# A change to a kernel

A Trainium2 kernel in raw Bass. Each change is traced through the code before it is run; then its result is given, and at the end why.

## The inputs

From the reference program:

~~~python
D_MODEL = 1024
BATCH = 1
SEQ = 256
DEPTH = 2
N_MIXERS = 2
N_CONV_LAYERS = (DEPTH + 1) // 2
N_ATTN_LAYERS = DEPTH // 2
D_FF = 2816
CONV_WIDTH = 31
DIFF_HEAD_DIM = 64
N_DIFF_HEADS = D_MODEL // (2 * DIFF_HEAD_DIM)
Q_BLOCK = 128
EPS = 1e-6
kernel_name = "hybrid_conformer_conv_diff_attn_macaron"
_drawn_inputs = setup_inputs
def setup_inputs(seed: int = 0) -> dict:
    key = jax.random.key(seed)
    ks = jax.random.split(key, 24)
    D, F, W, H, d = D_MODEL, D_FF, CONV_WIDTH, N_DIFF_HEADS, DIFF_HEAD_DIM
    NC, NA = N_CONV_LAYERS, N_ATTN_LAYERS
    nrm = lambda k, shape, s: jax.random.normal(k, shape, jnp.float32) * s
    gain = lambda k, shape: 1.0 + nrm(k, shape, 0.02)
    return {
        "x": nrm(ks[0], (BATCH, SEQ, D), 1.0),
        "ffn_norm": gain(ks[1], (DEPTH, 2, D)),
        "ffn_w_in": nrm(ks[2], (DEPTH, 2, D, 2 * F), D ** -0.5),
        "ffn_w_out": nrm(ks[3], (DEPTH, 2, F, D), F ** -0.5),
        "mix_norm": gain(ks[4], (DEPTH, D)),
        "conv_w_in": nrm(ks[5], (NC, D, 2 * D), D ** -0.5),
        "conv_b_in": nrm(ks[6], (NC, 2 * D), 0.02),
        "conv_dw": nrm(ks[7], (NC, W, D), W ** -0.5),
        "conv_dw_b": nrm(ks[8], (NC, D), 0.02),
        "conv_ln_g": gain(ks[9], (NC, D)),
        "conv_ln_b": nrm(ks[10], (NC, D), 0.02),
        "conv_w_out": nrm(ks[11], (NC, D, D), D ** -0.5),
        "conv_b_out": nrm(ks[12], (NC, D), 0.02),
        "attn_w_qkv": nrm(ks[13], (NA, D, 3 * D), D ** -0.5),
        "attn_q_norm": gain(ks[14], (NA, d)),
        "attn_k_norm": gain(ks[15], (NA, d)),
        "attn_lq1": nrm(ks[16], (NA, d), 0.1),
        "attn_lk1": nrm(ks[17], (NA, d), 0.1),
        "attn_lq2": nrm(ks[18], (NA, d), 0.1),
        "attn_lk2": nrm(ks[19], (NA, d), 0.1),
        "attn_subln_g": gain(ks[20], (NA, 2 * d)),
        "attn_w_out": nrm(ks[21], (NA, D, D), D ** -0.5),
    }
def setup_inputs(seed=0):
    import zlib
    import numpy as np
    out = dict(_drawn_inputs(seed))
    spreads = {}
    factors = {'ffn_norm': 3.373,
     'mix_norm': 2.917,
     'conv_b_in': 3.73,
     'conv_ln_g': 3.484,
     'conv_ln_b': 3.742,
     'attn_q_norm': 7.459,
     'attn_k_norm': 7.827,
     'attn_subln_g': 6.488}
    for name, (base, spread) in spreads.items():
        noise = np.random.default_rng([zlib.crc32(name.encode()), seed]).standard_normal(out[name].shape)
        drawn = base * np.exp(spread * noise) if base else spread * noise
        out[name] = __import__('jax').numpy.asarray(drawn.astype(out[name].dtype))
    for name, factor in factors.items():
        out[name] = (out[name] * factor).astype(out[name].dtype)
    return out
~~~

## The kernel

This version passes the check below. Parts that the changes do not touch are left out, as marked.

~~~python
import math
from contextlib import ExitStack
import numpy as np
import concourse.bass as bass
from concourse import mybir
ALU = mybir.AluOpType
ACT = mybir.ActivationFunctionType
F32 = mybir.dt.float32
F32R = mybir.dt.float32r
AX_X = mybir.AxisListType.X
P = 128
D = 1024
T = 256
TT = T // P
KT = D // P
F = 2816
W = 31
PAD = W - 1
# ... lines 19 to 25 left out
CH = 256
FCH = F // CH
BANK = 512
UNIT = 2048
HALF = UNIT // 2
# ... lines 31 to 43 stand in the diff
UNIT0, CHUNK0, OUT0, FFN0 = [], [], [], []
_u = _c = _o = _f = 0
# ... lines 46 to 55 left out
CONV, ATTN = 1, 4
# ... lines 57 to 59 left out
POWER_AT = {key: n for n, key in enumerate(POWERS)}
GROUP = 4
# ... lines 62 to 70 stand in the diff
        def sem(name):
            return ctx.enter_context(nc.semaphore(name))
# ... lines 73 to 76 left out
        xg = sb("xg", [P, TT, D])
# ... lines 78 to 80 left out
        h_hi = sb("h_hi", [P, 2, 2, T], F32R)
        h_lo = sb("h_lo", [P, 2, 2, T], F32R)
# ... lines 83 to 85 left out
        ident = consts[:, 0:P]
        dist = consts[:, P:3 * P]
        ss = sb("ss", [P, 6, TT, 2])
# ... lines 89 to 95 stand in the diff
        pg = ctx.enter_context(nc.psum_tensor("pg", [P, 2, BANK], F32))
        pt = ctx.enter_context(nc.psum_tensor("pt", [P, 2, BANK], F32))
        at = 0
        ab = mix[:, at:at + TT * BANK].rearrange("p (t n) -> p t n", t=TT)
        at += TT * BANK
# ... lines 101 to 131 stand in the diff
        qT = mix[:, at:at + H * T].rearrange("p (h n) -> p h n", h=H)
        at += H * T
# ... lines 134 to 137 left out
        sc = mix[:, at:at + 2 * 2 * T].rearrange("p (s c n) -> p s c n", s=2, c=2)
        at += 2 * 2 * T
# ... lines 140 to 147 stand in the diff
        lam4 = small[:, 4:4 + 4 * DH].rearrange("p (a d) -> p a d", a=4)
        lsum = small[:, 260:262]
# ... lines 150 to 180 left out
        h_hi_done = sem("h_hi_done")
        h_lo_done = sem("h_lo_done")
# ... lines 183 to 196 stand in the diff
        sig_done = sem("sig_done")
        ab_done = sem("ab_done")
        u_turned = sem("u_turned")
        pad_zero = sem("pad_zero")
        u_placed = sem("u_placed")
        tap_done = sem("tap_done")
        c_turned = sem("c_turned")
        ln_b_set = sem("ln_b_set")
        ln_done = [sem(f"ln_done{t}") for t in range(TT)]
# ... lines 206 to 226 left out
        on_done = sem("on_done")
        on_turned = sem("on_turned")
# ... lines 229 to 244 stand in the diff
                return ffn_w_in[layer, which].rearrange("(k p) n -> p k n", p=P), F
            if kind == "conv":
                return conv_w_in[0].rearrange("(k p) n -> p k n", p=P), D
            return attn_w_qkv[0].rearrange("(k p) n -> p k n", p=P), None
        def w_out_source(s):
            kind, layer, which, _ = STAGES[s]
# ... lines 251 to 253 left out
        def _(sp):
# ... lines 255 to 257 left out
            def load_first(s, n, c, part, i=0):
                slot_free(n, i)
                src, apart = w_in_source(s)
                dst = raw[n % RAW][:].rearrange("p (k n) -> p k n", k=4)
                rows = slice(4 * part, 4 * part + 4)
                for g in range(2):
                    if apart is not None:
                        sp.dma_start(dst[:, :, g * CH:(g + 1) * CH],
                                     src[:, rows, bass.ds(c * CH + g * apart, CH)]).then_inc(raw_ready[n % RAW], 16)
                    else:
                        two = slice(4 * part + 2 * g, 4 * part + 2 * g + 2)
                        sp.dma_start(dst[:, 2 * g:2 * g + 2, :],
                                     src[:, two, bass.ds(QKV_CHUNKS[c] * BANK, BANK)]).then_inc(raw_ready[n % RAW], 16)
            def load_second(s, n, c, i=0):
                slot_free(n, i)
                src = w_out_source(s)
                dst = raw[n % RAW][:].rearrange("p (k n) -> p k n", k=2)
                for g in range(2):
                    sp.dma_start(dst[:, g:g + 1, :], src[:, bass.ds(c * 2 + g, 1), :]).then_inc(raw_ready[n % RAW], 16)
# ... lines 277 to 300 left out
            for half in range(2):
                for t in range(TT):
                    sp.wait_ge(x_ready, 4 * 5 + 2 * half + t + 1)
                    sp.dma_start(out[0, t * P:(t + 1) * P, half * BANK:(half + 1) * BANK],
                                 xs[:, t, half * BANK:(half + 1) * BANK]).then_inc(out_stored, 16)
            sp.wait_ge(out_stored, 16 * 4)
        @block.gpsimd
        def _(pool):
# ... lines 309 to 321 stand in the diff
                src, dst = {"turn": lambda: (msq[:, a, :], rstd[:, a, :]), "ln": lambda: (ln_v, ln_r),
                            "qk": lambda: (grp[:, t, :], grr[:, t, :]), "out": lambda: (grp[:, t, 0:GROUP], grr[:, t, 0:GROUP])}[kind]()
                if kind == "turn" and a == CONV:
                    for half in range(2):
                        pool.wait_ge(turned, 4 * CONV + 2 * half + 2)
# ... lines 327 to 329 left out
                pool.wait_ge(mean_done, n + 1)
                nc.gpsimd.tensor_tensor(dst, src, exponent[:, 0:src.shape[-1]], ALU.pow).then_inc(power_done, 1)
# ... lines 332 to 353 stand in the diff
                        for c in range(2):
                            for b, v in enumerate((attn_q_norm, attn_k_norm)):
                                pool.dma_start(gq[c * DH:(c + 1) * DH, b:b + 1],
                                               v[0].rearrange("(d a) -> d a", a=1)).then_inc(at_loaded, 16)
                        pool.dma_start(gs, attn_subln_g[0].rearrange("(d a) -> d a", a=1)).then_inc(at_loaded, 16)
# ... lines 359 to 361 left out
        def _(pe):
            def unit_ready(n, i=0):
                pe.wait_ge(lo_done, 2 * (n + 1) + i * 2 * RING)
            def products(dst, stat_hi, stat_lo, moves, first, last, begins, ends=None):
# ... lines 366 to 371 left out
                for j, (m_hi, _) in enumerate(moves):
                    mm = pe.matmul(dst[j], stat_lo, m_hi, start=False, stop=last)
                    if ends is not None:
                        mm.then_inc(ends, 1)
            def first_unit(n, part, banks, hooks={}, i=0, norm=None):
                if n:
                    unit_ready(n, i)
                else:
                    pe.wait_ge(lo_done, 1)
                hi, lo = w_hi[n % RING], w_lo[n % RING]
                pieces = [(k, t) for k in range(4) for t in range(TT)]
                if norm is not None:
                    pieces.sort(key=lambda piece: piece[1])
                for j, (k, t) in enumerate(pieces):
                    if j in hooks:
                        hooks[j]()
                    if norm is not None and k == 0:
                        pe.wait_ge(a_lo_done, 4 * norm + 2 * part + t + 1)
                    if n == 0 and j == 2:
                        unit_ready(n)
                    kt = 4 * part + k
                    cols = slice(k * BANK, (k + 1) * BANK)
                    tok = slice(t * P, (t + 1) * P)
                    end = kt == KT - 1
                    products([banks[t]], a_hi[:, kt, tok], a_lo[:, kt, tok], [(hi[:, cols], lo[:, cols])],
                             kt == 0, end, j == 0, chunk_done if end else None)
            def second_unit(s, n, left, first, last, hooks={}, i=0, by_tile=False):
                unit_ready(n, i)
                hi, lo = w_hi[n % RING], w_lo[n % RING]
                def part(k, t, halves, end, begins):
# ... lines 402 to 422 left out
            def turn(r, half, t):
                pe.wait_ge(xg_ready, 4 * r + 2 * half + t + 1)
                if half:
                    pe.wait_ge(a_lo_done, 4 * r + t + 1)
                for k in range(4):
# ... lines 428 to 442 stand in the diff
                banks0 = [acc[:, 2 * t, :] for t in range(TT)]
                def turn_hidden(c, i=0):
# ... lines 445 to 449 left out
                    mm.then_inc(hid_turned, 1)
                def hidden_ready(c, i=0):
# ... lines 452 to 458 stand in the diff
                    n = u + 2 + 3 * (c - 1)
                    first_unit(n, 0, banks, {4: lambda: turn_hidden(c - 1, 0)} if first else {}, i)
# ... lines 461 to 472 left out
            def conv(s):
                u, c0 = UNIT0[s], CHUNK0[s]
                chunks = STAGES[s][3]
# ... lines 476 to 482 stand in the diff
                                              hid[:, t, k * P:(k + 1) * P], ident)
                    mm.then_inc(u_turned, 1)
                for c in range(chunks):
                    banks = [(acc if c % 2 else pg)[:, t, :] for t in range(TT)]
                    if c >= 2:
                        pe.wait_ge(chunk_out, 2 * (c0 + c - 1))
                    if c == 0:
                        enter(s, banks)
# ... lines 491 to 533 stand in the diff
                    second_unit(s, u + 2 * chunks + w, a_left(w), w == 0, w == KT // 2 - 1)
            def attn(s):
# ... lines 536 to 644 left out
        def _(act):
# ... lines 646 to 652 left out
            def tick(n, i=0, mid=None):
                if n + AHEAD < UNITS:
                    round_half(n + AHEAD, 0, i)
                if mid is not None:
                    mid()
                if n + AHEAD < UNITS:
                    round_half(n + AHEAD, 1, i)
            def turn(r, half, t):
                act.wait_ge(turned, 4 * r + 2 * half + t + 1)
                nc.scalar.copy(a_hi[:, 4 * half:4 * half + 4, t * P:(t + 1) * P],
                               pt[:, t, :].rearrange("p (k n) -> p k n", k=4)).then_inc(a_hi_done, 1)
# ... lines 664 to 672 left out
            def enter(s):
                n = UNIT0[s] + AHEAD
                for half in range(2):
                    for t in range(TT):
                        turn(s, half, t)
                    for t in range(TT):
                        square(s, half, t)
                    round_half(n, half)
            def ffn(s):
                f, u, c0 = FFN0[s], UNIT0[s], CHUNK0[s]
                def gate(c, i=0):
                    for t in range(TT):
                        act.wait_ge(chunk_done, 2 * (c0 + c) + t + 1 + i * 4)
                        src = pg[:, t, 0:CH] if c else acc[:, 2 * t, 0:CH]
                        nc.scalar.activation(sil[:, t, :], src, ACT.Silu,
                                             scale=rstd[:, s, t:t + 1]).then_inc(silu_done, 1)
                def hidden(c, i=0):
                    act.wait_ge(hid_turned, FCH * f + c + 1 + i * 2)
                    nc.scalar.copy(h_hi[:, c % 2, :, :].rearrange("p k n -> p (k n)"), pt[:, 0, :]).then_inc(h_hi_done, 1)
# ... lines 692 to 707 left out
                if s:
                    tick(u + 1)
# ... lines 710 to 719 stand in the diff
                    n = u + 2 + 3 * (c - 1)
                    if not skip_first:
# ... lines 722 to 735 left out
            def conv(s):
                u, c0 = UNIT0[s], CHUNK0[s]
# ... lines 738 to 765 stand in the diff
                        tick(u + 2 * c, 0, lambda: place(c - 1))
# ... lines 767 to 788 stand in the diff
                tick(u + 2 * chunks)
                for w in range(1, 4):
                    tick(u + 2 * chunks + w)
            def attn(s):
                u, c0 = UNIT0[s], CHUNK0[s]
                def take(c):
                    for t in range(TT):
                        act.wait_ge(chunk_done, 2 * (c0 + c) + t + 1)
                        src = acc[:, 2 + t, :] if c % 2 else pg[:, t, :]
                        if c not in Q_OR_K:
                            nc.scalar.activation(vv[:, t, (c // 3) * BANK:(c // 3 + 1) * BANK], src, ACT.Copy,
                                                 scale=rstd[:, s, t:t + 1]).then_inc(qkv_out, 1)
                            continue
                        m = Q_OR_K.index(c)
                        if m and t == 0:
                            act.wait_ge(q_turned, TT * m)
                        nc.scalar.activation(xg[:, 0, t * BANK:(t + 1) * BANK], src, ACT.Copy,
                                             scale=rstd[:, s, t:t + 1])
                        nc.scalar.activation(xg[:, 1, t * BANK:(t + 1) * BANK], src, ACT.Square,
                                             scale=rstd[:, s, t:t + 1]).then_inc(qkv_out, 1)
                def place_q(m):
                    dst, a = (qT, 0) if m % 2 == 0 else (kT, 1)
                    if m == 0:
                        act.wait_ge(at_loaded, 16 * 9)
                    for t in range(TT):
                        act.wait_ge(q_turned, 2 * m + t + 1)
                        nc.scalar.activation(dst[:, GROUP * (m // 2):GROUP * (m // 2 + 1), t * P:(t + 1) * P],
                                             pt[:, t, :].rearrange("p (k n) -> p k n", k=4), ACT.Copy,
                                             scale=gq[:, a:a + 1]).then_inc(q_placed, 1)
                def set_bias(h):
                    if h >= 2:
                        act.wait_ge(mx_done, 2 * h - 2)
                    nc.scalar.activation(bias[:, h % 2, :], dist, ACT.Copy, scale=-2.0 ** (-8.0 * (h + 1) / H)).then_inc(bias_set, 1)
# ... lines 822 to 828 left out
                def place_p(n):
# ... lines 830 to 833 left out
                    nc.scalar.copy(aT[:, n % 2, :, :].rearrange("p b n -> p (b n)")[:, 0:keys],
                                   pt[:, 0, 0:keys]).then_inc(p_placed, 1)
# ... lines 836 to 929 left out
        def _(dve):
            links = [0]
            def link(ins):
                links[0] += 1
                ins.then_inc(step, 1)
                dve.wait_ge(step, links[0])
# ... lines 936 to 942 left out
            def tick(n, i=0, mid=None):
                if n + AHEAD < UNITS:
                    rest_half(n + AHEAD, 0, i)
                if mid is not None:
                    mid()
                if n + AHEAD < UNITS:
                    rest_half(n + AHEAD, 1, i)
# ... lines 950 to 972 left out
            def enter(s, scale):
                if s == 0:
                    for half in range(2):
                        for t in range(TT):
                            times_gain(s, half, t)
                    for t in range(TT):
                        turn_rest(s, 0, t)
                    for n in range(3):
                        rest_half(n, 0)
                        rest_half(n, 1)
                    for t in range(TT):
                        turn_rest(s, 1, t)
                    token_factors(s)
                    rest_half(3, 0)
                    rest_half(3, 1)
                    tick(UNIT0[s])
                    return
                n = UNIT0[s] + AHEAD
                for t in range(TT):
                    update(s, 0, t, scale)
                    times_gain(s, 0, t)
                for t in range(TT):
                    update(s, 1, t, scale)
                    turn_rest(s, 0, t)
                    times_gain(s, 1, t)
                rest_half(n, 0)
                for t in range(TT):
                    turn_rest(s, 1, t)
                token_factors(s)
                rest_half(n, 1)
            def ffn(s):
                f, u, c0 = FFN0[s], UNIT0[s], CHUNK0[s]
                def gated(c, i=0):
                    for t in range(TT):
                        dve.wait_ge(silu_done, 2 * (FCH * f + c) + t + 1 + i * 4)
                        src = pg[:, t, CH:2 * CH] if c else acc[:, 2 * t, CH:2 * CH]
                        nc.vector.scalar_tensor_tensor(out=hid[:, t, :], in0=src,
                                                       scalar=rstd[:, s, t:t + 1], in1=sil[:, t, :],
                                                       op0=ALU.mult, op1=ALU.mult).then_inc(chunk_out, 1)
                def hidden(c, i=0):
                    dve.wait_ge(h_hi_done, FCH * f + c + 1 + i * 2)
                    nc.vector.tensor_tensor(h_lo[:, c % 2, :, :].rearrange("p k n -> p (k n)"), pt[:, 0, :],
                                            h_hi[:, c % 2, :, :].rearrange("p k n -> p (k n)").bitcast(F32),
                                            ALU.subtract).then_inc(h_lo_done, 1)
                if s:
                    tick(u + 1)
# ... lines 1019 to 1026 stand in the diff
                    n = u + 2 + 3 * (c - 1)
                    if not skip_first:
# ... lines 1029 to 1042 left out
            def conv(s):
                u, c0 = UNIT0[s], CHUNK0[s]
                chunks = STAGES[s][3]
                def glu(c):
                    src = acc if c % 2 else pg
                    dve.wait_ge(bin_loaded[c * CH // BANK], 16)
                    for t in range(TT):
                        dve.wait_ge(chunk_done, 2 * (c0 + c) + t + 1)
                        nc.vector.scalar_tensor_tensor(
                            out=ab[:, t, :].rearrange("p (g n) -> p g n", g=2),
                            in0=src[:, t, :].rearrange("p (g n) -> p g n", g=2),
                            scalar=rstd[:, s, t:t + 1], in1=b_in[:, :, c * CH:(c + 1) * CH],
                            op0=ALU.mult, op1=ALU.add).then_inc(ab_done, 1)
# ... lines 1056 to 1120 stand in the diff
                    mm = nc.vector.tensor_tensor(xs[:, t, :], xs[:, t, :], b_out, ALU.add)
                link(mm)
                for w in range(1, 4):
                    tick(u + 2 * chunks + w)
            def attn(s):
# ... lines 1126 to 1136 left out
                def norm(scaled, t, n, power, done):
# ... lines 1138 to 1140 left out
                    nc.vector.tensor_tensor(groups(scaled, t, n), groups(scaled, t, n), factors, ALU.mult).then_inc(done, 1)
                def mean_squares(t, n, under):
                    g = grp[:, t, 0:BANK // n]
                    link(nc.vector.reduce_sum(g, groups(halves(1), t, n), AX_X))
                    nc.vector.tensor_scalar(g, g, under / n, under * EPS, ALU.mult, ALU.add).then_inc(mean_done, 1)
# ... lines 1146 to 1239 left out
            for s, (kind, _, _, _) in enumerate(STAGES):
                enter(s, 0.5 if s and STAGES[s - 1][0] == "ffn" else 1.0)
                {"ffn": ffn, "conv": conv, "attn": attn}[kind](s)
# ... lines 1243 to 1255 stand in the diff
        arrays[f"in_{name}"] = a
        args.append(nc.dram_tensor(f"in_{name}", a.shape, mybir.dt.from_np(a.dtype), kind="ExternalInput").ap())
    away = np.arange(P)[:, None] + P - np.arange(2 * P)[None, :]
# ... lines 1259 to 1264 stand in the diff
~~~

## The check

Each version is built for the chip and then run in the instruction-level simulator with its race detector on. The run must end, and the outputs must be finite and agree with the reference within bounds. A version can fail by a data race, a semaphore race, a deadlock, NaN or inf, wrong values, a read of memory that it has not written, or a refusal by the build. The simulator fills memory that was never written with NaN and refuses most reads of bytes that still belong to an earlier tile.

## Change 1, to the kernel above

~~~diff
--- before.py
+++ after.py
@@ -31,13 +31,16 @@
 RAW = 3
 RING = 6
 AHEAD = 4
-MIX = 7600
-VK = 4
-PK = KT - VK
-SLOTS = 3
-DIAGS = 2 * SLOTS
+MIX = 7552
+VK = 3
 ROWS = W + 3
-HEAD, STEP, TAIL = 3, 2 * SLOTS, 4
+PC = 64
+GROUPS = (D - VK * P) // PC
+SHIFTS = 16
+LAG = SHIFTS - 1
+HALVES = 2 * GROUPS
+HALF_COLS = SHIFTS * PC
+DIAG_RING = 4
 STAGES = [("ffn", 0, 0, FCH), ("conv", 0, 0, 2 * D // BANK), ("ffn", 0, 1, FCH),
           ("ffn", 1, 0, FCH), ("attn", 1, 0, 3 * D // BANK), ("ffn", 1, 1, FCH)]
 SECOND = {"ffn": FCH, "conv": KT // 2, "attn": KT // 2}
@@ -62,9 +65,11 @@
 QKV_CHUNKS = [0, 2, 4, 1, 3, 5]
 Q_OR_K = [0, 1, 3, 4]
 STEPS = H * TT
-def trunk(nc, x, ffn_norm, ffn_w_in, ffn_w_out, mix_norm, conv_w_in, conv_b_in, conv_dw, conv_dw_b,
-          conv_ln_g, conv_ln_b, conv_w_out, conv_b_out, attn_w_qkv, attn_q_norm, attn_k_norm,
-          attn_lq1, attn_lk1, attn_lq2, attn_lk2, attn_subln_g, attn_w_out, shape_consts, out):
+EARLY = 4
+TAPS_DONE = [VK * W - EARLY - 2, VK * W - EARLY - 1, VK * W]
+def trunk(nc, x, ffn_norm, ffn_w_in, ffn_w_out, mix_norm, conv_w_in, conv_b_in, conv_w_out, conv_b_out,
+          attn_w_qkv, attn_q_norm, attn_k_norm, attn_lq1, attn_lk1, attn_lq2, attn_lk2, attn_subln_g,
+          attn_w_out, shape_consts, conv_table, conv_diags, out):
     with ExitStack() as ctx:
         def sb(name, shape, dt=F32):
             return ctx.enter_context(nc.sbuf_tensor(name, shape, dt))
@@ -89,7 +94,7 @@
         rstd = sb("rstd", [P, 6, TT])
         msq = sb("msq", [P, 6, TT])
         exponent = sb("exponent", [P, 8])
-        more_diags = sb("more_diags", [P, 2, DIAGS - 3, P], F32R)
+        diags = sb("diags", [P, DIAG_RING, HALF_COLS])
         mix = sb("mix", [P, MIX])
         junk = mix[:, 0:2 * BANK].rearrange("p (t n) -> p t n", t=TT)
         acc = ctx.enter_context(nc.psum_tensor("acc", [P, 4, BANK], F32))
@@ -101,31 +106,26 @@
         sg = sil
         up = mix[:, at:at + VK * (PAD + T)].rearrange("p (k n) -> p k n", k=VK)
         at += VK * (PAD + T)
+        up2 = mix[:, at:at + GROUPS * (LAG + P)].rearrange("p (g n) -> p g n", g=GROUPS)
+        at += GROUPS * (LAG + P)
         cv = mix[:, at:at + KT * T].rearrange("p (k n) -> p k n", k=KT)
         at += KT * T
-        rows = cv[:].rearrange("p k n -> p (k n)")[0:ROWS, 0:D]
+        cv2 = cv[:, VK:KT, :].rearrange("p k (h n) -> p (k h) n", h=2)
+        table = mix[:, at:at + KT * ROWS + GROUPS]
         chan = mix[:, at:at + KT * ROWS].rearrange("p (k w) -> p k w", k=KT)
         at += KT * ROWS
-        tap_hi = mix[:, at:at + PK * W].rearrange("p (k w) -> p k w", k=PK).bitcast(F32R)
-        at += PK * W
-        tap_lo = mix[:, at:at + PK * W].rearrange("p (k w) -> p k w", k=PK)
-        at += PK * W
+        group_b = mix[:, at:at + GROUPS]
+        at += GROUPS
         b_out = mix[:, at:at + D]
         at += D
-        bn = mix[:, at:at + 24].rearrange("p (t a s) -> p t a s", t=TT, a=2)
-        at += 24
-        mv = mix[:, at:at + 4].rearrange("p (t a) -> p t a", t=TT)
+        bn = mix[:, at:at + 48].rearrange("p (t a s) -> p t a s", t=2, a=4)
+        at += 48
+        mv = mix[:, at:at + 4].rearrange("p (t a) -> p t a", t=2)
         at += 4
-        ln_v, ln_r, ln_b = mix[:, at:at + 2], mix[:, at + 2:at + 4], mix[:, at + 4:at + 5]
-        at += 5
+        ln_v, ln_r, ln_b = mix[:, at:at + 2], mix[:, at + 2:at + 4], mix[:, at + 4:at + 6]
+        at += 6
         warm = mix[:, at:at + 1]
         at += 1
-        in_h = [h[:].rearrange("p a k n -> p (a k n)") for h in (h_hi, h_lo)]
-        up_hi, up_lo = (h[:, 0:2 * (PAD + T)].rearrange("p (k n) -> p k n", k=2) for h in in_h)
-        def diag(part, d):
-            slot, here = d % DIAGS, 3
-            first = 2 * (PAD + T) + slot * P
-            return in_h[part][:, first:first + P] if slot < here else more_diags[:, part, slot - here, :]
         assert at <= MIX
         b_in = xg
         at = 0
@@ -140,8 +140,8 @@
         aT = hs[:, 0, :, :].rearrange("p t (b n) -> p t b n", n=P)
         bias = hs[:, 1, :, :]
         o_sb = gain[:, 0, :].rearrange("p (t n) -> p t n", t=TT)
-        small = mix[:, at:at + 400]
-        at += 400
+        small = mix[:, at:at + 384]
+        at += 384
         assert at <= MIX
         gq = small[:, 0:2]
         gs = small[:, 2:3]
@@ -183,14 +183,9 @@
         acc_done = sem("acc_done")
         out_stored = sem("out_stored")
         step = sem("step")
-        rows_loaded = sem("rows_loaded")
-        rows_turned = sem("rows_turned")
-        chan_set = sem("chan_set")
-        tap_lo_set = sem("tap_lo_set")
+        table_loaded = sem("table_loaded")
         b_out_loaded = sem("b_out_loaded")
-        up_lo_set = sem("up_lo_set")
-        diag_hi_set = sem("diag_hi_set")
-        diag_lo_set = sem("diag_lo_set")
+        diag_loaded = [sem(f"diag_loaded{i}") for i in range(DIAG_RING)]
         diag_used = sem("diag_used")
         cv_taken = sem("cv_taken")
         bin_loaded = [sem("bin_loaded0"), sem("bin_loaded1")]
@@ -229,16 +224,10 @@
         o_hi_done = sem("o_hi_done")
         o_lo_done = sem("o_lo_done")
         block = ctx.enter_context(nc.Block())
-        def over_taps(engine, pair, do, after_head=None):
-            for j in range(HEAD):
-                do(pair * W + j, j, 0)
-            if after_head is not None:
-                after_head()
-            with engine.Fori(0, (W - HEAD - TAIL) // STEP) as i:
-                for j in range(HEAD, HEAD + STEP):
-                    do(pair * W + j, i * STEP + j, i)
-            for j in range(W - TAIL, W):
-                do(pair * W + j, j, 0)
+        def sums(g):
+            return acc[:, 2 + g % 2, 0:P]
+        def by_parity(j):
+            return (pg, pt)[j // 2][:, j % 2, :].rearrange("p (i n) -> p i n", i=2)
         def w_in_source(s):
             kind, layer, which, _ = STAGES[s]
             if kind == "ffn":
@@ -309,13 +298,16 @@
             gains = [ffn_norm[0, 0], mix_norm[0], ffn_norm[0, 1], ffn_norm[1, 0], mix_norm[1], ffn_norm[1, 1]]
             def load_gain(n):
                 pool.dma_start(gain[:, n % 2, :], gains[n].partition_broadcast(P)).then_inc(gain_loaded[n % 2], 16)
+            def load_diags(h):
+                if h >= DIAG_RING:
+                    pool.wait_ge(diag_used, h - DIAG_RING + 1)
+                pool.dma_start(diags[:, h % DIAG_RING, :], conv_diags[h]).then_inc(diag_loaded[h % DIAG_RING], 16)
             pool.wait_ge(x_loaded[TT - 1], 16)
             load_gain(1)
-            pool.dma_start(rows[0:W, :], conv_dw[0]).then_inc(rows_loaded, 16)
-            for a, v in enumerate((conv_dw_b, conv_ln_g, conv_ln_b)):
-                pool.dma_start(rows[W + a:W + a + 1, :], v).then_inc(rows_loaded, 16)
+            pool.dma_start(table, conv_table).then_inc(table_loaded, 16)
             pool.dma_start(b_out, conv_b_out[0].partition_broadcast(P)).then_inc(b_out_loaded, 16)
             nc.gpsimd.memset(up[:, :, 0:PAD], 0.0).then_inc(pad_zero, 1)
+            nc.gpsimd.memset(up2[:, :, 0:LAG], 0.0).then_inc(pad_zero, 1)
             nc.gpsimd.memset(exponent[:, :], -0.5).then_inc(exponent_set, 1)
             pool.wait_ge(exponent_set, 1)
             for n, (kind, a, t) in enumerate(POWERS):
@@ -332,22 +324,12 @@
                 if kind == "turn" and a < 4:
                     pool.wait_ge(xg_ready, 4 * (a + 1))
                     load_gain(a + 2)
+                if kind == "turn" and a == 0:
+                    for h in range(DIAG_RING):
+                        load_diags(h)
                 if kind == "turn" and a == CONV:
-                    pool.wait_ge(tap_lo_set, 1)
-                    def lower(n, j, i):
-                        if n >= SLOTS:
-                            pool.wait_ge(diag_used, n - SLOTS + 1 + i * STEP)
-                        for b in range(2):
-                            mm = nc.gpsimd.tensor_tensor(diag(1, 2 * n + b), ident,
-                                                         tap_lo[:, 2 * (n // W) + b, bass.ds(j, 1)].to_broadcast([P, P]),
-                                                         ALU.mult)
-                        mm.then_inc(diag_lo_set, 1)
-                    pool.wait_ge(acc_done, 4 * CONV)
-                    pool.wait_ge(pad_zero, 1)
-                    for padded in (up_hi, up_lo):
-                        nc.gpsimd.tensor_copy(padded[:, :, 0:PAD], up[:, 0:2, 0:PAD]).then_inc(pad_zero, 1)
-                    for pair in range(PK // 2):
-                        over_taps(pool, pair, lower)
+                    for h in range(DIAG_RING, HALVES):
+                        load_diags(h)
                 if kind == "turn" and a == CONV + 1:
                     pool.wait_ge(x_ready, 4 * (CONV + 1))
                     with nc.allow_non_contiguous_dma(reason="per-feature vectors, once"):
@@ -428,15 +410,10 @@
                     mm = pe.transpose(pt[:, t, k * P:(k + 1) * P],
                                       xg[:, t, half * BANK + k * P:half * BANK + (k + 1) * P], ident)
                 mm.then_inc(turned, 1)
-            def enter(s, banks, extra=None):
+            def enter(s, banks):
                 turn(s, 0, 1)
                 first_unit(UNIT0[s], 0, banks, {5: lambda: turn(s, 1, 0), 6: lambda: turn(s, 1, 1)}, norm=s)
-                first_unit(UNIT0[s] + 1, 1, banks, {0: extra} if extra is not None else {}, norm=s)
-            def turn_rows():
-                pe.wait_ge(rows_loaded, 16 * 4)
-                for k in range(KT):
-                    mm = pe.transpose(acc[:, 3, k * ROWS:(k + 1) * ROWS], rows[:, k * P:(k + 1) * P], ident[0:ROWS, 0:ROWS])
-                mm.then_inc(rows_turned, 1)
+                first_unit(UNIT0[s] + 1, 1, banks, norm=s)
             def ffn(s):
                 f, u, o0 = FFN0[s], UNIT0[s], OUT0[s]
                 banks = [pg[:, t, :] for t in range(TT)]
@@ -452,7 +429,7 @@
                     pe.wait_ge(h_lo_done, FCH * f + c + 1 + i * 2)
                 def left(slot):
                     return lambda k: (h_hi[:, slot, k, :], h_lo[:, slot, k, :])
-                enter(s, banks0, turn_rows if s == 0 else None)
+                enter(s, banks0)
                 def chunk(c, b, i, first):
                     if c > 1:
                         pe.wait_ge(chunk_out, 2 * (o0 + c) + i * 4)
@@ -476,7 +453,7 @@
                 def turn_u(c):
                     pe.wait_ge(chunk_out, 2 * (c0 + c + 1))
                     if c >= 2:
-                        pe.wait_ge(u_placed, c - 1)
+                        pe.wait_ge(u_placed, 2 * c - 2)
                     for k in range(2):
                         for t in range(TT):
                             mm = pe.transpose(pt[:, c % 2, (2 * k + t) * P:(2 * k + t + 1) * P],
@@ -491,43 +468,58 @@
                     else:
                         first_unit(u + 2 * c, 0, banks, {4: lambda: turn_u(c - 1)})
                         first_unit(u + 2 * c + 1, 1, banks)
-                for pair in range(PK // 2):
-                    first = chunks - PK // 2 + pair
-                    if pair:
-                        pe.wait_ge(u_placed, first + 1)
-                    pe.wait_ge(up_lo_set, pair + 1)
-                    pe.wait_ge(pad_zero, 3)
-                    def shifted(n, j, i):
-                        pe.wait_ge(diag_hi_set, n + 1 + i * STEP)
-                        pe.wait_ge(diag_lo_set, n + 1 + i * STEP)
-                        begins, ends = n % W == 0, n % W == W - 1
-                        for b in range(2):
-                            dst = acc[:, 2 - 2 * pair + b, 0:T]
-                            d_hi, d_lo = diag(0, 2 * n + b), diag(1, 2 * n + b)
-                            u_hi, u_lo = up_hi[:, b, bass.ds(j, T)], up_lo[:, b, bass.ds(j, T)]
-                            pe.matmul(dst, d_hi, u_hi, start=begins, stop=False)
-                            pe.matmul(dst, d_hi, u_lo, start=False, stop=False)
-                            mm = pe.matmul(dst, d_lo, u_hi, start=False, stop=ends)
+                def taps(g):
+                    pe.wait_ge(u_placed, VK + g // 2 + 1)
+                    if g >= 2:
+                        pe.wait_ge(cv_taken, g - 1)
+                    for h in (2 * g, 2 * g + 1):
+                        pe.wait_ge(diag_loaded[h % DIAG_RING], 16 * (h // DIAG_RING + 1))
+                        for i in range(SHIFTS // 2):
+                            b = h % 2 * (SHIFTS // 2) + i
+                            mm = pe.matmul(sums(g), diags[:, h % DIAG_RING, i * P:(i + 1) * P],
+                                           up2[:, g, LAG - b:LAG - b + P], start=b == 0, stop=b == SHIFTS - 1)
                         mm.then_inc(diag_used, 1)
-                    over_taps(pe, pair, shifted, (lambda: turn_u(chunks - 1)) if pair == 0 else None)
-                for k0, k1 in ((4, 6), (0, 4), (6, 8)):
-                    for t, banks in enumerate((pg, pt)):
-                        for k in range(k0, k1):
-                            a = k // 4
-                            if t == 0 and k % 2 == 0:
-                                if k < VK:
-                                    pe.wait_ge(tap_done, W * (k + 2))
-                                else:
-                                    pe.wait_ge(cv_taken, k - VK + 2)
-                            mm = pe.transpose(banks[:, a, (k % 4) * P:(k % 4 + 1) * P], cv[:, k, t * P:(t + 1) * P], ident)
-                        if k0 != 4:
-                            mm.then_inc(c_turned, 1)
+                def turn_group(g):
+                    pe.wait_ge(cv_taken, g + 1)
+                    k, half = VK + g // 2, g % 2
+                    at = k % 2 * P + half * PC
+                    return pe.transpose(by_parity(k // 2)[:, :, at:at + PC], cv2[:, g, :], ident)
+                def turn_tile(k):
+                    pe.wait_ge(tap_done, TAPS_DONE[k])
+                    for i in range(2):
+                        mm = pe.transpose(by_parity(k // 2)[:, i, k % 2 * P:(k % 2 + 1) * P],
+                                          cv[:, k, :].rearrange("p (m i) -> p i m", i=2)[:, i, :], ident)
+                    return mm
+                pe.wait_ge(pad_zero, 2)
+                taps(0)
+                taps(1)
+                turn_u(chunks - 1)
+                for g in range(2, 6):
+                    taps(g)
+                pe.wait_ge(u_placed, KT)
+                taps(6)
+                for g in (2, 3):
+                    turn_group(g)
+                taps(7)
+                turn_group(4)
+                turn_group(5).then_inc(c_turned, 1)
+                taps(8)
+                turn_group(6)
+                taps(9)
+                turn_group(7)
+                for g in (0, 1):
+                    turn_group(g)
+                turn_tile(0)
+                turn_tile(1).then_inc(c_turned, 1)
+                turn_tile(2).then_inc(c_turned, 1)
+                turn_group(8)
+                turn_group(9).then_inc(c_turned, 1)
                 for j in range(KT // 2):
-                    for t in range(TT):
-                        pe.wait_ge(ln_done[t], j // 2 + 1)
+                    pe.wait_ge(ln_done[j // 2], 2)
+                    for i in range(2):
                         for k in range(2):
-                            mm = pe.transpose((pt if j % 2 else pg)[:, j // 2, k * T + t * P:k * T + (t + 1) * P],
-                                              xg[:, t, (2 * j + k) * P:(2 * j + k + 1) * P], ident)
+                            mm = pe.transpose((pg, pt)[j // 2][:, j % 2, k * T + i * P:k * T + (i + 1) * P],
+                                              xg[:, i, (2 * j + k) * P:(2 * j + k + 1) * P], ident)
                     mm.then_inc(n_turned, 1)
                 for w in range(KT // 2):
                     pe.wait_ge(s_lo_done, w + 1)
@@ -710,10 +702,6 @@
                 act.wait_ge(power_done, POWER_AT["turn", s, 0] + 1)
                 gate(0)
                 if s == 0:
-                    act.wait_ge(rows_turned, 1)
-                    nc.scalar.copy(chan[:].rearrange("p k w -> p (k w)"), acc[:, 3, 0:KT * ROWS]).then_inc(chan_set, 1)
-                    act.wait_ge(chan_set, 1)
-                    nc.scalar.copy(tap_hi, chan[:, VK:KT, 0:W]).then_inc(chan_set, 1)
                     tick(u + 1)
                 tick(u + 2, 0, lambda: hidden(0))
                 def chunk(c, i, skip_first):
@@ -738,28 +726,24 @@
                 chunks = STAGES[s][3]
                 def place(c):
                     act.wait_ge(u_turned, c + 1)
-                    dst = up[:, 2 * c:2 * c + 2, :] if 2 * c < VK else up_hi
-                    if 2 * c > VK:
-                        act.wait_ge(diag_used, W * (c - VK // 2))
-                    nc.scalar.copy(dst[:, :, PAD:PAD + T],
-                                   pt[:, c % 2, :].rearrange("p (k n) -> p k n", k=2)).then_inc(u_placed, 1)
+                    for k in (2 * c, 2 * c + 1):
+                        src = pt[:, c % 2, k % 2 * T:(k % 2 + 1) * T]
+                        if k < VK:
+                            mm = nc.scalar.copy(up[:, k, PAD:PAD + T], src)
+                        else:
+                            for half in range(2):
+                                for i in range(2):
+                                    mm = nc.scalar.copy(up2[i * PC:(i + 1) * PC, 2 * (k - VK) + half, LAG:LAG + P],
+                                                        src[half * PC:(half + 1) * PC, :].rearrange("p (m i) -> p i m", i=2)[:, i, :])
+                        mm.then_inc(u_placed, 1)
                 def sigmoids(c):
                     for t in range(TT):
                         act.wait_ge(ab_done, 2 * c + t + 1)
                         nc.scalar.activation(sg[:, t, :], ab[:, t, CH:2 * CH], ACT.Sigmoid).then_inc(sig_done, 1)
-                def upper(n, j, i):
-                    if n >= SLOTS:
-                        act.wait_ge(diag_used, n - SLOTS + 1 + i * STEP)
-                    for b in range(2):
-                        mm = nc.scalar.activation(diag(0, 2 * n + b), ident, ACT.Copy,
-                                                  scale=tap_hi[:, 2 * (n // W) + b, bass.ds(j, 1)].bitcast(F32))
-                    mm.then_inc(diag_hi_set, 1)
-                def take(pair):
-                    act.wait_ge(diag_used, W * (pair + 1))
-                    for b in range(2):
-                        k = VK + 2 * pair + b
-                        nc.scalar.activation(cv[:, k, :], acc[:, 2 - 2 * pair + b, 0:T], ACT.Identity,
-                                             bias=chan[:, k, W:W + 1]).then_inc(cv_taken, 1)
+                def take(g):
+                    act.wait_ge(diag_used, 2 * (g + 1))
+                    nc.scalar.activation(cv2[:, g, :], sums(g), ACT.Identity, bias=group_b[:, g:g + 1]).then_inc(cv_taken, 1)
+                act.wait_ge(table_loaded, 16)
                 enter(s)
                 for c in range(chunks):
                     if c:
@@ -767,22 +751,26 @@
                     tick(u + 2 * c + 1)
                     if c < chunks - 1:
                         sigmoids(c)
-                over_taps(act, 0, upper, lambda: sigmoids(chunks - 1))
+                sigmoids(chunks - 1)
+                take(0)
+                take(1)
                 place(chunks - 1)
-                over_taps(act, 1, upper, lambda: take(0))
-                take(1)
+                for g in range(2, GROUPS):
+                    take(g)
                 nc.scalar.activation(warm, chan[:, 0, 0:1], ACT.Silu)
                 act.wait_ge(power_done, POWER_AT["ln", 0, 0] + 1)
                 act.wait_ge(ln_b_set, 1)
-                for a in range(2):
-                    nc.scalar.activation(xg[:, 1, a * BANK:(a + 1) * BANK], pt[:, a, :], ACT.Identity,
-                                         bias=ln_b, scale=ln_r[:, 1:2]).then_inc(ln_done[1], 1)
+                for i in range(2):
+                    nc.scalar.activation(xg[:, i, BANK:2 * BANK].rearrange("p (b n) -> p b n", b=2),
+                                         pt[:, :, i * T:(i + 1) * T], ACT.Identity,
+                                         bias=ln_b[:, i:i + 1], scale=ln_r[:, i:i + 1]).then_inc(ln_done[1], 1)
                 for j in range(KT // 2):
                     act.wait_ge(n_turned, j + 1)
                     for k in range(2):
                         kt = 2 * j + k
-                        mm = nc.scalar.activation(cv[:, kt, :], (pt if j % 2 else pg)[:, j // 2, k * T:(k + 1) * T], ACT.Silu,
-                                                  bias=chan[:, kt, W + 2:W + 3], scale=chan[:, kt, W + 1:W + 2])
+                        mm = nc.scalar.activation(cv[:, kt, :].rearrange("p (m i) -> p i m", i=2),
+                                                  (pg, pt)[j // 2][:, j % 2, k * T:(k + 1) * T].rearrange("p (i m) -> p i m", i=2),
+                                                  ACT.Silu, bias=chan[:, kt, W + 2:W + 3], scale=chan[:, kt, W + 1:W + 2])
                     mm.then_inc(act_done, 1)
                     act.wait_ge(act_done, j + 1)
                     nc.scalar.copy(a_hi[:, 2 * j:2 * j + 2, :], cv[:, 2 * j:2 * j + 2, :]).then_inc(s_hi_done, 1)
@@ -1019,8 +1007,6 @@
                 power_ready("turn", s, 0)
                 gated(0)
                 if s == 0:
-                    dve.wait_ge(chan_set, 2)
-                    nc.vector.tensor_tensor(tap_lo, chan[:, VK:KT, 0:W], tap_hi.bitcast(F32), ALU.subtract).then_inc(tap_lo_set, 1)
                     tick(u + 1)
                 tick(u + 2, 0, lambda: hidden(0))
                 def chunk(c, i, skip_first):
@@ -1056,65 +1042,67 @@
                     for t in range(TT):
                         dve.wait_ge(sig_done, 2 * c + t + 1)
                         nc.vector.tensor_tensor(hid[:, t, :], ab[:, t, 0:CH], sg[:, t, :], ALU.mult).then_inc(chunk_out, 1)
-                def first_tap(c):
-                    dve.wait_ge(u_placed, c + 1)
-                    for k in (2 * c, 2 * c + 1):
-                        nc.vector.tensor_scalar(cv[:, k, :], up[:, k, 0:T], chan[:, k, 0:1], chan[:, k, W:W + 1],
-                                                ALU.mult, ALU.add).then_inc(tap_done, 1)
-                def more_taps(c, start, stop, step):
-                    with dve.Fori(0, (stop - start) // step) as i:
-                        for j in range(start, start + step):
-                            for b, k in enumerate((2 * c, 2 * c + 1)):
-                                dve.wait_ge(tap_done, 2 * (W * c + j - 1) + b + 1 + i * 2 * step)
-                                nc.vector.scalar_tensor_tensor(
-                                    out=cv[:, k, :], in0=up[:, k, bass.ds(i * step + j, T)],
-                                    scalar=chan[:, k, bass.ds(i * step + j, 1)], in1=cv[:, k, :],
-                                    op0=ALU.mult, op1=ALU.add).then_inc(tap_done, 1)
-                def lower_input(c):
-                    dve.wait_ge(u_placed, c + 1)
-                    nc.vector.tensor_tensor(up_lo[:, :, PAD:PAD + T], pt[:, c % 2, :].rearrange("p (k n) -> p k n", k=2),
-                                            up_hi[:, :, PAD:PAD + T].bitcast(F32), ALU.subtract).then_inc(up_lo_set, 1)
-                dve.wait_ge(pad_zero, 1)
+                def tap(k, j):
+                    if j == 0:
+                        dve.wait_ge(u_placed, k + 1)
+                        mm = nc.vector.tensor_scalar(cv[:, k, :], up[:, k, 0:T], chan[:, k, 0:1], chan[:, k, W:W + 1],
+                                                     ALU.mult, ALU.add)
+                    else:
+                        dve.wait_ge(tap_done, tapped[k])
+                        mm = nc.vector.scalar_tensor_tensor(out=cv[:, k, :], in0=up[:, k, j:j + T], scalar=chan[:, k, j:j + 1],
+                                                            in1=cv[:, k, :], op0=ALU.mult, op1=ALU.add)
+                    mm.then_inc(tap_done, 1)
+                    tapped[VK] += 1
+                    tapped[k] = tapped[VK]
+                tapped = [0] * (VK + 1)
+                dve.wait_ge(pad_zero, 2)
+                dve.wait_ge(table_loaded, 16)
                 power_ready("turn", s, 0)
                 tick(u + 1)
                 glu(0)
                 tick(u + 2)
                 tick(u + 3)
                 glu(1)
-                first_tap(0)
-                more_taps(0, 1, 5, 2)
+                for j in range(0, EARLY):
+                    tap(0, j)
+                    tap(1, j)
                 tick(u + 4)
+                glu(2)
+                for j in range(EARLY, 2 * EARLY):
+                    tap(0, j)
+                    tap(1, j)
+                    tap(2, j - EARLY)
                 tick(u + 5)
-                glu(2)
-                more_taps(0, 5, 9, 2)
-                tick(u + 6)
-                lower_input(2)
-                tick(u + 7)
                 glu(3)
-                more_taps(0, 9, W - 2, 5)
-                more_taps(0, W - 2, W, 1)
-                first_tap(1)
-                more_taps(1, 1, 3, 1)
-                lower_input(3)
-                more_taps(1, 3, W, 7)
-                for a in range(2):
-                    for t, banks in enumerate((pg, pt)):
-                        dve.wait_ge(c_turned, 2 * a + t + 1)
-                        mm = nc.vector.bn_stats(bn[:, t, a, :], banks[:, a, :])
-                        if a == 1:
-                            link(mm)
-                            link(nc.vector.bn_aggr(mv[:, t, :], bn[:, t, :, :]))
+                for j in range(2 * EARLY, W):
+                    tap(0, j)
+                    tap(1, j)
+                    tap(2, j - EARLY)
+                for j in range(W - EARLY, W):
+                    tap(2, j)
+                assert tapped[:VK] == TAPS_DONE
+                for n, j in enumerate((2, 0, 1, 3)):
+                    dve.wait_ge(c_turned, n + 1)
+                    for i in range(2):
+                        mm = nc.vector.bn_stats(bn[:, i, j, :], by_parity(j)[:, i, :])
+                link(mm)
+                for i in range(2):
+                    mm = nc.vector.bn_aggr(mv[:, i, :], bn[:, i, :, :])
+                link(mm)
                 nc.vector.tensor_scalar(ln_v, mv[:, :, 1], EPS, None, ALU.add).then_inc(mean_done, 1)
                 power_ready("ln", 0, 0)
-                nc.vector.scalar_tensor_tensor(out=ln_b, in0=mv[:, 1, 0:1], scalar=-1.0, in1=ln_r[:, 1:2],
+                nc.vector.scalar_tensor_tensor(out=ln_b, in0=mv[:, :, 0], scalar=-1.0, in1=ln_r,
                                                op0=ALU.mult, op1=ALU.mult).then_inc(ln_b_set, 1)
-                for a in range(2):
-                    nc.vector.tensor_scalar(xg[:, 0, a * BANK:(a + 1) * BANK], pg[:, a, :],
-                                            mv[:, 0, 0:1], ln_r[:, 0:1], ALU.subtract, ALU.mult).then_inc(ln_done[0], 1)
+                for i in range(2):
+                    nc.vector.tensor_scalar(xg[:, i, 0:BANK].rearrange("p (b n) -> p b n", b=2),
+                                            pg[:, :, i * T:(i + 1) * T], mv[:, i, 0:1], ln_r[:, i:i + 1],
+                                            ALU.subtract, ALU.mult).then_inc(ln_done[0], 1)
                 for j in range(KT // 2):
                     dve.wait_ge(s_hi_done, j + 1)
                     nc.vector.tensor_tensor(a_lo[:, 2 * j:2 * j + 2, :], cv[:, 2 * j:2 * j + 2, :],
                                             a_hi[:, 2 * j:2 * j + 2, :].bitcast(F32), ALU.subtract).then_inc(s_lo_done, 1)
+                tick(u + 6)
+                tick(u + 7)
                 dve.wait_ge(b_out_loaded, 16)
                 tick(u + 2 * chunks)
                 for t in range(TT):
@@ -1243,13 +1231,26 @@
             for half in range(2):
                 for t in range(TT):
                     update(len(STAGES), half, t, 0.5)
-NAMES = ["x", "ffn_norm", "ffn_w_in", "ffn_w_out", "mix_norm", "conv_w_in", "conv_b_in", "conv_dw", "conv_dw_b",
-         "conv_ln_g", "conv_ln_b", "conv_w_out", "conv_b_out", "attn_w_qkv", "attn_q_norm", "attn_k_norm",
-         "attn_lq1", "attn_lk1", "attn_lq2", "attn_lk2", "attn_subln_g", "attn_w_out"]
+NAMES = ["x", "ffn_norm", "ffn_w_in", "ffn_w_out", "mix_norm", "conv_w_in", "conv_b_in", "conv_w_out", "conv_b_out",
+         "attn_w_qkv", "attn_q_norm", "attn_k_norm", "attn_lq1", "attn_lk1", "attn_lq2", "attn_lk2", "attn_subln_g",
+         "attn_w_out"]
+def conv_layouts(dw, dw_b, ln_g, ln_b):
+    per = np.concatenate([dw, dw_b[None], ln_g[None], ln_b[None]], axis=0)
+    per = per.T.reshape(KT, P, ROWS).transpose(1, 0, 2).reshape(P, KT * ROWS)
+    late = dw_b[VK * P:].reshape(GROUPS, PC).T
+    table = np.concatenate([per, np.concatenate([late, late], axis=0)], axis=1)
+    taps = dw[::-1, VK * P:].reshape(W, GROUPS, PC)
+    spread = np.zeros((GROUPS, 2, PC, 2 * SHIFTS, PC), np.float32)
+    c = np.arange(PC)
+    for q in range(W):
+        spread[:, 0, c, q, c] = taps[q]
+        spread[:, 1, c, q + 1, c] = taps[q]
+    spread = spread.reshape(GROUPS, P, 2, HALF_COLS).transpose(0, 2, 1, 3).reshape(HALVES, P, HALF_COLS)
+    return np.ascontiguousarray(table), np.ascontiguousarray(spread)
 def kernel(**inputs):
     import concourse.bacc as bacc
     from concourse.bass_utils import run_bass_kernel_spmd as run
-    nc = bacc.Bacc("TRN2", target_bir_lowering=False, num_devices=1)
+    nc = bacc.Bacc("TRN2", target_bir_lowering=False, num_devices=1, dynamic_dma_scratch_size=4096)
     arrays, args = {}, []
     for name in NAMES:
         a = np.ascontiguousarray(inputs[name])
@@ -1259,6 +1260,10 @@
     consts = np.concatenate([np.eye(P), np.where(away < 0, FAR, away)], axis=1).astype(np.float32)
     arrays["in_consts"] = consts
     args.append(nc.dram_tensor("in_consts", consts.shape, F32, kind="ExternalInput").ap())
+    table, spread = conv_layouts(*(np.asarray(inputs[n])[0] for n in ("conv_dw", "conv_dw_b", "conv_ln_g", "conv_ln_b")))
+    for name, a in (("in_conv_table", table), ("in_conv_diags", spread)):
+        arrays[name] = a
+        args.append(nc.dram_tensor(name, a.shape, mybir.dt.from_np(a.dtype), kind="ExternalInput").ap())
     y = nc.dram_tensor("out_y", (1, T, D), F32, kind="ExternalOutput").ap()
     trunk(nc, *args, y)
     return run(nc, [arrays], core_ids=[0]).results[0]["out_y"]
~~~

### Trace

**Step 1. Inventory, in the diff's order.**
- Constants: MIX 7600→7552, VK 4→3, new PC=64, GROUPS=(1024-384)/64=10, SHIFTS=16, LAG=15, HALVES=20, HALF_COLS=1024, DIAG_RING=4.
- EARLY=4 and TAPS_DONE=[87,88,93]; the `trunk` signature changes.
- `diags` replaces `more_diags`.
- The mix layout gains up2, cv2, table and group_b, a larger bn, and an ln_b of two columns. `small` goes 400→384.
- Semaphores: table_loaded, diag_loaded[4] and diag_used stay or arrive; rows, tap_lo, up_lo and diag_hi/lo go.
- `over_taps` gives way to `sums` (acc banks 2, 3) and `by_parity` (pg, pt).
- Pool: table load, up2 memset, diag loads.
- PE: turn_rows removed, turn_u threshold changed, taps, turn_group, turn_tile, new norm transposes.
- ACT: place, take, norm, Silu.
- DVE: tap, two ticks moved late, bn_stats per parity.
- Host: conv_layouts, scratch 4096.

**Step 2. Space.**
Conv part of mix: 1024+858+1430+2048+272+10+1024+48+4+6+1 = 6725 ≤ 7552. The attention part has omitted terms. With qT 2048, an equal kT, vv 2048, sc 1024 and small 384 it would be 7552, just passing `assert at <= MIX`.
SBUF: diags 16384 B less 3072 B, mix down 192 B, so +13120 B. If the scratch was the usual 16 KiB, 4096 gives back 12288, net +832 B.
Estimated total: raw 24576, w_hi/w_lo 98304, xs and xg 16384, a_hi/a_lo 16384, h 8192, hs 4096, gain 8192, consts 1536, mix 30208, diags 16384, small ones about 224. That is 224480, and with 4096 it is 228576 against 229376. Some of those allocations are omitted, so this is an estimate; it fits by about 800 B.

**Step 3. Is the table algebra right?**
Reference form: y[t]=Σ dw[j]·u[t-30+j], so with q=30-j, `taps = dw[::-1...]` gives taps[q] for u[t-q]. up2 partition i*64+c, column 15+m holds u[2m+i]. The matmul for b reads `LAG-b`, which is u[2(m-b)+i]. Stationary columns b*128+o*64+c are q'=2b+o. For i=0, q=q'; for i=1, q=q'-1, matching `spread[:, 1, c, q + 1, c]`. The largest index is 31 < 32. The indexed target is (10,64), as is taps[q]. Half h%2=1 carries b=8..15, and `b = h % 2 * 8 + i` agrees. b=15 starts at column 0 inside the zeroed 15. The bias is stacked twice for the two parities. The result is token 2m+o on partition o*64+c, as required.

**Step 4. Table and arguments.**
The table is 272+10=282 columns, equal to `KT * ROWS + GROUPS`. Positional order NAMES, consts, conv_table, conv_diags, y matches the signature. ACT and DVE both wait `table_loaded, 16` before reading chan or group_b. No wait remains on a removed semaphore: chan_set, tap_lo_set, rows_turned and up_lo_set go with their waits.

**Step 5. Diag ring.**
Loads 0..3 go in at turn 0. Load h waits diag_used ≥ h-3: h=4 waits 1, h=19 waits 16. PE waits `16 * (h // DIAG_RING + 1)`: h=0: 16, h=4: 32, h=19: 80. One load per slot is in flight, because diag_used follows PE's wait for the previous one. Can Pool, stuck at diag_used 16, starve anybody? Value 16 arrives after taps(7), which needs u_placed 8 and cv_taken 6, neither from Pool. The "ln" power is wanted only after all taps.

**Step 6. place and turn_u.**
Each place adds 2, total 8. turn_u(2) waits 2, turn_u(3) waits 4: place(0) and place(1). c=1: k=2 goes to up, k=3 to up2. Source partitions 64..127 to destination 0..63 is a 64-row ACT copy between aligned starts; the Trainium skill forbids only partition steps past dim 0. Four copies precede one increment; ACT is strict FIFO.

**Step 7. Could the engines deadlock?**
DVE reaches glu(2) after tick(u+4), which needs ACT's round of u+8, whose raw slot needs lo of u+5 from tick(u+1). Chunk 3 needs u+6 and u+7, rested by tick(u+2) and tick(u+3). tap(2,0) wants u_placed 3 from place(1) in ACT's tick(u+4), fed by turn_u(1), fed by glu(1). ACT's tick(u+7) rounds u+11, raw slot freed by lo of u+8 from DVE tick(u+4), earlier than glu(3). ACT then runs sigmoids(3), take(0), take(1), place(3); PE runs taps(0), taps(1), turn_u(3). These match. The late tick(u+6) and tick(u+7) supply u+10 and u+11, first used at w=2, with s_lo_done needing neither. ACT's later tick(u+9) comes after its s_hi copies. No cycle.

**Step 8. acc banks.**
sums alternates banks 2 and 3. taps(2) waits cv_taken 1 (take(0)), taps(9) waits 8 (take(7)). take(g) waits diag_used 2(g+1). Chunk 3 and glu(3) use acc banks 0 and 1. Start is set at b==0 only, and nothing else writes that bank within the group.

**Step 9. Tap counts.**
Phases: 8, then 12 → 20, then 23×3 → 89, then 4 → 93. The last three-way round sets 87, 88, 89; the tail brings tile 2 to 93. The assert holds. Each in-place tap waits its own predecessor's number, so the same-engine read after write is closed.

**Step 10. Transposes into pg and pt.**
Tiles 0,1 → pg0; 2,3 → pg1; 4,5 → pt0; 6,7 → pt1. Groups 2..5 end in c_turned 1 (pt0), tiles 0,1 in 2 (pg0), tile 2 with groups 0,1 in 3 (pg1), groups 6..9 in 4 (pt1). DVE's order (2,0,1,3) fits, never reading a bank PE still writes. pt is first overwritten after `pe.wait_ge(u_placed, KT)`, so place is finished with it. glu(2), the last pg reader, precedes turn_u(2). The output [P,2,64] holds 128 elements in (parity, channel) order, matching cv2's partitions. All operands are F32.

**Step 11. Norm.**
bn is 2×4×6=48; each entry covers 256 channels of one parity. The final bn_stats and bn_aggr are linked. ln_b=-mean·rstd over [P,2]. DVE normalises pg into channels 0..511, ACT pt into 512..1023. PE waits ln_done[0] ≥ 2 before overwriting pg and ln_done[1] ≥ 2 before pt. Transposes place parity i at k*T+i*P; Silu writes through "(m i) -> p i m", restoring token 2m+i. PE writes pg1 while ACT reads pg0: separate banks. xg's old b_in contents are last read by glu(3), ordered before through power_done.

**Step 12. Weighing.**
The thinnest points are SBUF space, the omitted uses of `small` between 262 and 384, and the builder accepting the split transpose output. None shows a fault in the printed lines. The riskiest new access is PE overwriting pt while ACT may still place from it, closed by `pe.wait_ge(u_placed, KT)`. The forecast is that the version passes.

Verdict before the run: it passes the check (chance of passing: 84 in 100).

### Result

The version passed the check. It also gave the right result on a Trainium2 chip.

## Why change 1 passed

A near version failed with a data race:

~~~text
PsumBankConflict: PSUM bank conflict (core 0): Activation READ(acc) and the earlier PE WRITE(acc) both use PSUM bank 2, partitions 0-31, and nothing orders them: the earlier instruction is PE instruction #1118 and engine Activation is only synchronized with PE instructions through #1108.
Prior Instruction I-1580 :  PE Matmult out=[dt.float32@acc_set+1280:[[2048, 128], [1, 128]]] in=[dt.float32@mix_set+2174:[[7552, 128], [1, 128]], dt.float32@diags_set+1152:[[4096, 128], [1, 128]]] start_tensor_calc=False stop_tensor_calc=False tile_size=(128, 128) tile_position=(0, 0) 
[cut]
~~~

From that version to this one (the hunks that bear on the fault; one other is left out):

~~~diff
--- before.py
+++ after.py
@@ -42,5 +42,4 @@
 HALF_COLS = SHIFTS * PC
 DIAG_RING = 4
-BANK_GROUPS = BANK // P
 STAGES = [("ffn", 0, 0, FCH), ("conv", 0, 0, 2 * D // BANK), ("ffn", 0, 1, FCH),
           ("ffn", 1, 0, FCH), ("attn", 1, 0, 3 * D // BANK), ("ffn", 1, 1, FCH)]
@@ -227,5 +226,5 @@
         block = ctx.enter_context(nc.Block())
         def sums(g):
-            return acc[:, 2 + g // BANK_GROUPS % 2, g % BANK_GROUPS * P:(g % BANK_GROUPS + 1) * P]
+            return acc[:, 2 + g % 2, 0:P]
         def by_parity(j):
             return (pg, pt)[j // 2][:, j % 2, :].rearrange("p (i n) -> p i n", i=2)
@@ -472,6 +471,6 @@
                 def taps(g):
                     pe.wait_ge(u_placed, VK + g // 2 + 1)
-                    if g >= 2 * BANK_GROUPS:
-                        pe.wait_ge(cv_taken, g - 2 * BANK_GROUPS + 1)
+                    if g >= 2:
+                        pe.wait_ge(cv_taken, g - 1)
                     for h in (2 * g, 2 * g + 1):
                         pe.wait_ge(diag_loaded[h % DIAG_RING], 16 * (h // DIAG_RING + 1))
@@ -517,6 +516,6 @@
                 turn_group(9).then_inc(c_turned, 1)
                 for j in range(KT // 2):
+                    pe.wait_ge(ln_done[j // 2], 2)
                     for i in range(2):
-                        pe.wait_ge(ln_done[i], j // 2 + 1)
                         for k in range(2):
                             mm = pe.transpose((pg, pt)[j // 2][:, j % 2, k * T + i * P:k * T + (i + 1) * P],
@@ -754,14 +753,16 @@
                         sigmoids(c)
                 sigmoids(chunks - 1)
+                take(0)
+                take(1)
                 place(chunks - 1)
-                for g in range(GROUPS):
+                for g in range(2, GROUPS):
                     take(g)
                 nc.scalar.activation(warm, chan[:, 0, 0:1], ACT.Silu)
                 act.wait_ge(power_done, POWER_AT["ln", 0, 0] + 1)
                 act.wait_ge(ln_b_set, 1)
-                for a in range(2):
-                    nc.scalar.activation(xg[:, 1, a * BANK:(a + 1) * BANK].rearrange("p (b n) -> p b n", b=2),
-                                         (pg, pt)[a][:, :, T:2 * T], ACT.Identity,
-                                         bias=ln_b, scale=ln_r[:, 1:2]).then_inc(ln_done[1], 1)
+                for i in range(2):
+                    nc.scalar.activation(xg[:, i, BANK:2 * BANK].rearrange("p (b n) -> p b n", b=2),
+                                         pt[:, :, i * T:(i + 1) * T], ACT.Identity,
+                                         bias=ln_b[:, i:i + 1], scale=ln_r[:, i:i + 1]).then_inc(ln_done[1], 1)
                 for j in range(KT // 2):
                     act.wait_ge(n_turned, j + 1)
@@ -1091,9 +1092,9 @@
                 nc.vector.tensor_scalar(ln_v, mv[:, :, 1], EPS, None, ALU.add).then_inc(mean_done, 1)
                 power_ready("ln", 0, 0)
-                nc.vector.scalar_tensor_tensor(out=ln_b, in0=mv[:, 1, 0:1], scalar=-1.0, in1=ln_r[:, 1:2],
+                nc.vector.scalar_tensor_tensor(out=ln_b, in0=mv[:, :, 0], scalar=-1.0, in1=ln_r,
                                                op0=ALU.mult, op1=ALU.mult).then_inc(ln_b_set, 1)
-                for a in range(2):
-                    nc.vector.tensor_scalar(xg[:, 0, a * BANK:(a + 1) * BANK].rearrange("p (b n) -> p b n", b=2),
-                                            (pg, pt)[a][:, :, 0:T], mv[:, 0, 0:1], ln_r[:, 0:1],
+                for i in range(2):
+                    nc.vector.tensor_scalar(xg[:, i, 0:BANK].rearrange("p (b n) -> p b n", b=2),
+                                            pg[:, :, i * T:(i + 1) * T], mv[:, i, 0:1], ln_r[:, i:i + 1],
                                             ALU.subtract, ALU.mult).then_inc(ln_done[0], 1)
                 for j in range(KT // 2):
~~~

The tightest place is PSUM banks 2 and 3 of `acc`: ACT evacuates one group while PE accumulates the next. `return acc[:, 2 + g % 2, 0:P]` puts neighbouring groups in different banks, and `pe.wait_ge(cv_taken, g - 1)` makes `taps(g)` wait for `take(g-2)`, the last reader of its bank.

The near version packed four groups into a bank and waited only from g = 8. Its message fits: out offset 1280 is bank 2, column 256, so group 2. The up2 operand 2174 is 1882 + 2·143 + 6, so b = 9. diags 1152 is slot 1, i = 1, so h = 5. The ACT reader is likely `take(0)` or `take(1)`, which there followed `place(chunks - 1)`. Different columns of one bank give no protection. The rule is in the message and on the PSUM skill page: two engines must be ordered per bank and quadrant, not per address.

The norm changed likewise. Before, DVE read columns 0:T and ACT read T:2T of the same pg and pt banks with nothing ordering them; likely a second conflict, as reads against reads count on that page (not run). Now DVE reads only pg and ACT only pt, and `pe.wait_ge(ln_done[j // 2], 2)` holds PE back until that tensor's readers finish.

The trace in hindsight. The forecast was right. Step 8 decided it: alternating banks plus the `cv_taken` wait. It never set `take(g)` against `taps(g+1)` in so many words, and step 12 ranked the pt overwrite as the riskiest access instead. Step 11 gave pg to DVE and pt to ACT, but did not ask whether two readers may share a bank.

Step 6 is false in "forbids only partition steps past dim 0": the skill also demands that dim 0 step exactly one row and that an operand start at a multiple of its element size. The copies meet both.

Step 2's byte total and attention sum rested on left-out allocations; the pass settles that the space fits, and that the builder takes the split transpose output and the 64-partition copies. The chip run's right result covers these too.

To carry over. When small PSUM accumulators are packed or rotated so that one engine evacuates while another fills, or two engines split a read, check the banks in use at the same time: disjoint columns of one bank and quadrant still conflict unless the accesses are ordered, as by a semaphore wait.
